# Expert hidden-activation transpose moved from TensorE through PSUM to 32×32 VectorE block transposes, with the down-projection weight layout changed to match

A Trainium2 kernel in raw Bass, reviewed for correctness before it was run.

## The reference

~~~python
import math
import jax, jax.numpy as jnp
from jax import lax
import numpy as np
D_MODEL = 1024
BATCH = 1
SEQ = 512
DEPTH = 1
CHUNK = 64
Q_BLOCK = 128
D_PLE = 256
EPS = 1e-6
RET_HEADS = 4
RET_DK = 128
RET_DV = 128
RET_QK_WIDTH = RET_HEADS * RET_DK
RET_WIDTH = RET_HEADS * RET_DV
DIFF_HEADS = 4
DIFF_DH = 64
DIFF_DV = 2 * DIFF_DH
DIFF_QK_WIDTH = DIFF_HEADS * 2 * DIFF_DH
DIFF_WIDTH = DIFF_HEADS * DIFF_DV
MIX_WIDTH = RET_WIDTH + DIFF_WIDTH
IN_SPLITS = (RET_QK_WIDTH, RET_QK_WIDTH, RET_WIDTH, RET_WIDTH, DIFF_QK_WIDTH, DIFF_QK_WIDTH, DIFF_WIDTH)
IN_COLS = sum(IN_SPLITS)
N_GROUPS = 4
EXPERTS_PER_GROUP = 4
N_EXPERTS = N_GROUPS * EXPERTS_PER_GROUP
TOP_K_INNER = 2
D_EXPERT = 512
kernel_name = "hybrid_retention_diffattn_hmoe_ple"
def rmsnorm(x, g):
    xf = x.astype(jnp.float32)
    y = xf * lax.rsqrt(jnp.mean(xf * xf, axis=-1, keepdims=True) + EPS)
    return (y * g.astype(jnp.float32)).astype(x.dtype)
def retention(q, k, v, g):
    B, S, _ = q.shape
    nc = S // CHUNK
    dt = q.dtype
    f32 = jnp.float32
    def to_chunks(t, d):
        return t.astype(f32).reshape(B, nc, CHUNK, RET_HEADS, d).transpose(0, 1, 3, 2, 4)
    qc = to_chunks(q, RET_DK)
    kc = to_chunks(k, RET_DK) * (RET_DK ** -0.5)
    vc = to_chunks(v, RET_DV)
    log_g = jnp.log1p(-jnp.exp2(-5.0 - jnp.arange(RET_HEADS, dtype=f32)))
    pos = jnp.arange(CHUNK, dtype=f32)
    rel = pos[:, None] - pos[None, :]
    intra_decay = jnp.where(rel >= 0, jnp.exp(log_g[:, None, None] * jnp.maximum(rel, 0.0)), 0.0)
    q_decay = jnp.exp(log_g[:, None] * (pos + 1.0))
    k_decay = jnp.exp(log_g[:, None] * (CHUNK - 1.0 - pos))
    chunk_decay = jnp.exp(log_g * CHUNK)
    scores = jnp.einsum('bnhtd,bnhsd->bnhts', qc, kc) * intra_decay
    intra = jnp.einsum('bnhts,bnhse->bnhte', scores, vc)
    kv = jnp.einsum('bnhsd,bnhse->nbhde', kc * k_decay[:, :, None], vc)
    def step(state, kv_n):
        return chunk_decay[None, :, None, None] * state + kv_n, state
    _, prev = lax.scan(step, jnp.zeros((B, RET_HEADS, RET_DK, RET_DV), f32), kv)
    cross = jnp.einsum('bnhtd,nbhde->bnhte', qc * q_decay[:, :, None], prev)
    o = intra + cross
    o = o * lax.rsqrt(jnp.mean(o * o, axis=-1, keepdims=True) + EPS)
    o = o.transpose(0, 1, 3, 2, 4).reshape(B, S, RET_WIDTH)
    return (jax.nn.silu(g.astype(f32)) * o).astype(dt)
def diff_attention(q, k, v, lam, subln_g, lam_init):
    B, S, _ = q.shape
    nb = S // Q_BLOCK
    dt = q.dtype
    f32 = jnp.float32
    qh = q.astype(f32).reshape(B, S, DIFF_HEADS, 2, DIFF_DH) * (DIFF_DH ** -0.5)
    kh = k.astype(f32).reshape(B, S, DIFF_HEADS, 2, DIFF_DH)
    vh = v.astype(f32).reshape(B, S, DIFF_HEADS, DIFF_DV)
    qb = qh.reshape(B, nb, Q_BLOCK, DIFF_HEADS, 2, DIFF_DH).transpose(1, 0, 2, 3, 4, 5)
    slopes = jnp.exp2(-8.0 * jnp.arange(1, DIFF_HEADS + 1, dtype=f32) / DIFF_HEADS)
    key_pos = jnp.arange(S)
    def block(args):
        q_blk, start = args
        q_pos = start + jnp.arange(Q_BLOCK)
        s = jnp.einsum('bqhcd,bkhcd->bchqk', q_blk, kh)
        dist = jnp.abs(q_pos[:, None] - key_pos[None, :]).astype(f32)
        allowed = (key_pos[None, :] // CHUNK) <= (q_pos[:, None] // CHUNK)
        s = jnp.where(allowed, s - slopes[:, None, None] * dist, -jnp.inf)
        a = jax.nn.softmax(s, axis=-1)
        w = a[:, 0] - lam * a[:, 1]
        return jnp.einsum('bhqk,bkhe->bqhe', w, vh)
    o = lax.map(block, (qb, jnp.arange(nb) * Q_BLOCK))
    o = o.transpose(1, 0, 2, 3, 4).reshape(B, S, DIFF_HEADS, DIFF_DV)
    o = o * lax.rsqrt(jnp.mean(o * o, axis=-1, keepdims=True) + EPS) * subln_g.astype(f32)
    o = o * (1.0 - lam_init)
    return o.reshape(B, S, DIFF_WIDTH).astype(dt)
def hierarchical_moe(h, w_rg, b_rg, w_re, b_re, w_gate, w_up, w_down):
    B, S, D = h.shape
    f32 = jnp.float32
    t = h.reshape(B * S, D)
    lg = (t @ w_rg).astype(f32) + b_rg.astype(f32)
    g_idx = jnp.argmax(lg, axis=-1)
    g_w = jnp.take_along_axis(jax.nn.softmax(lg, axis=-1), g_idx[:, None], axis=-1)
    le = ((t @ w_re).astype(f32) + b_re.astype(f32)).reshape(-1, N_GROUPS, EXPERTS_PER_GROUP)
    le_sel = jnp.take_along_axis(le, g_idx[:, None, None], axis=1)[:, 0]
    top_v, top_i = lax.top_k(le_sel, TOP_K_INNER)
    top_w = jax.nn.softmax(top_v, axis=-1) * g_w
    w_in_group = jnp.sum(jax.nn.one_hot(top_i, EXPERTS_PER_GROUP, dtype=f32) * top_w[..., None], axis=1)
    combine = jax.nn.one_hot(g_idx, N_GROUPS, dtype=f32)[:, :, None] * w_in_group[:, None, :]
    combine = combine.reshape(-1, N_EXPERTS).astype(h.dtype)
    out = jnp.zeros_like(t)
    for gi in range(N_GROUPS):
        sl = slice(gi * EXPERTS_PER_GROUP, (gi + 1) * EXPERTS_PER_GROUP)
        hid = jax.nn.silu(jnp.einsum('td,edf->etf', t, w_gate[sl])) * jnp.einsum('td,edf->etf', t, w_up[sl])
        hid = hid * combine[:, sl].T[:, :, None]
        out = out + jnp.einsum('etf,efd->td', hid, w_down[sl])
    return out.reshape(B, S, D)
def setup_inputs(seed: int = 0) -> dict:
    key = jax.random.key(seed)
    ks = jax.random.split(key, 24)
    f32 = jnp.float32
    nrm = lambda k, shape, s: jax.random.normal(k, shape, f32) * s
    gain = lambda k, shape: 1.0 + 0.01 * jax.random.normal(k, shape, f32)
    return {
        "x": nrm(ks[0], (BATCH, SEQ, D_MODEL), 1.0),
        "p": nrm(ks[1], (DEPTH, BATCH, SEQ, D_PLE), 1.0),
        "norm_mix": gain(ks[2], (DEPTH, D_MODEL)),
        "w_in": nrm(ks[3], (DEPTH, D_MODEL, IN_COLS), D_MODEL ** -0.5),
        "lam_q1": nrm(ks[4], (DEPTH, DIFF_DH), 0.1),
        "lam_k1": nrm(ks[5], (DEPTH, DIFF_DH), 0.1),
        "lam_q2": nrm(ks[6], (DEPTH, DIFF_DH), 0.1),
        "lam_k2": nrm(ks[7], (DEPTH, DIFF_DH), 0.1),
        "diff_subln": gain(ks[8], (DEPTH, DIFF_DV)),
        "w_out": nrm(ks[9], (DEPTH, MIX_WIDTH, D_MODEL), MIX_WIDTH ** -0.5),
        "norm_ffn": gain(ks[10], (DEPTH, D_MODEL)),
        "w_router_group": nrm(ks[11], (DEPTH, D_MODEL, N_GROUPS), D_MODEL ** -0.5),
        "b_router_group": nrm(ks[12], (DEPTH, N_GROUPS), 0.01),
        "w_router_expert": nrm(ks[13], (DEPTH, D_MODEL, N_EXPERTS), D_MODEL ** -0.5),
        "b_router_expert": nrm(ks[14], (DEPTH, N_EXPERTS), 0.01),
        "w_gate": nrm(ks[15], (DEPTH, N_EXPERTS, D_MODEL, D_EXPERT), D_MODEL ** -0.5),
        "w_up": nrm(ks[16], (DEPTH, N_EXPERTS, D_MODEL, D_EXPERT), D_MODEL ** -0.5),
        "w_down": nrm(ks[17], (DEPTH, N_EXPERTS, D_EXPERT, D_MODEL), D_EXPERT ** -0.5),
        "norm_ple": gain(ks[18], (DEPTH, D_MODEL)),
        "w_ple_gate": nrm(ks[19], (DEPTH, D_MODEL, D_MODEL), D_MODEL ** -0.5),
        "w_ple_proj": nrm(ks[20], (DEPTH, D_PLE, D_MODEL), D_PLE ** -0.5),
        "norm_final": gain(ks[21], (D_MODEL,)),
    }
def reference(x, p, norm_mix, w_in, lam_q1, lam_k1, lam_q2, lam_k2, diff_subln, w_out,
              norm_ffn, w_router_group, b_router_group, w_router_expert, b_router_expert,
              w_gate, w_up, w_down, norm_ple, w_ple_gate, w_ple_proj, norm_final):
    f32 = jnp.float32
    for i in range(DEPTH):
        h = rmsnorm(x, norm_mix[i])
        proj = h @ w_in[i]
        rq, rk, rv, rg, dq, dk, dv = jnp.split(proj, np.cumsum(IN_SPLITS)[:-1].tolist(), axis=-1)
        lam_init = 0.8 - 0.6 * math.exp(-0.3 * i)
        lam = (jnp.exp(jnp.sum(lam_q1[i].astype(f32) * lam_k1[i].astype(f32)))
               - jnp.exp(jnp.sum(lam_q2[i].astype(f32) * lam_k2[i].astype(f32))) + lam_init)
        mix = jnp.concatenate([retention(rq, rk, rv, rg),
                               diff_attention(dq, dk, dv, lam, diff_subln[i], lam_init)], axis=-1)
        x = x + mix @ w_out[i]
        h = rmsnorm(x, norm_ffn[i])
        x = x + hierarchical_moe(h, w_router_group[i], b_router_group[i], w_router_expert[i],
                                 b_router_expert[i], w_gate[i], w_up[i], w_down[i])
        gate = jax.nn.sigmoid(rmsnorm(x, norm_ple[i]) @ w_ple_gate[i])
        x = x + gate * (p[i] @ w_ple_proj[i])
    return rmsnorm(x, norm_final)
_drawn_inputs = setup_inputs
def setup_inputs(seed=0):
    import zlib
    import numpy as np
    out = dict(_drawn_inputs(seed))
    spreads = {}
    factors = {'norm_mix': 3.078,
     'lam_k1': 3.126,
     'lam_q2': 3.169,
     'diff_subln': 8.0,
     'norm_ffn': 5.287,
     'b_router_group': 7.957,
     'b_router_expert': 5.427,
     'norm_ple': 8.0,
     'norm_final': 5.483}
    for name, (base, spread) in spreads.items():
        noise = np.random.default_rng([zlib.crc32(name.encode()), seed]).standard_normal(out[name].shape)
        drawn = base * np.exp(spread * noise) if base else spread * noise
        out[name] = __import__('jax').numpy.asarray(drawn.astype(out[name].dtype))
    for name, factor in factors.items():
        out[name] = (out[name] * factor).astype(out[name].dtype)
    return out
~~~

## The kernel before

This version passed the check below.

Parts that the change does not touch are left out, as marked.

~~~python
from contextlib import ExitStack
import numpy as np
import concourse.bass as bass
from concourse import mybir
F32 = mybir.dt.float32
F32R = mybir.dt.float32r
I32 = mybir.dt.int32
U32 = mybir.dt.uint32
ALU = mybir.AluOpType
ACT = mybir.ActivationFunctionType
X = mybir.AxisListType.X
P = 128
SEQ, D = 512, 1024
NT = SEQ // P
KD = D // P
CHUNK = 64
HEADS = 4
DK = 128
EPS = 1e-6
LAM_INIT = 0.2
D_PLE = 256
N_GROUPS, PER_GROUP, N_EXPERTS, D_EXPERT = 4, 4, 16, 512
TOP_K = 2
NR = N_GROUPS + N_EXPERTS
BLK = 64
GRP = 32
ROW_BUFS = 2
LOADS_0 = 8
LOADS_1 = 64
GROUP = 6
MAX_GROUPS = (TOP_K * SEQ - N_EXPERTS) // GRP + N_EXPERTS
MAX_BLOCKS = GROUP * (-(-(MAX_GROUPS // 2) // GROUP)) + 1
TABLE = MAX_BLOCKS + 3
GROUPS = 2 * TABLE
QUADS = P // GRP
SMALL = 2 * P + 4 + 64 + GROUPS + 5 + P + 16 + 2
HALF = D // 2
N_PAIRS = TOP_K * SEQ
UC = 256
QKV = 512
PARTS = [3072, 2048, 2560, 0, 512, 1024, 1536]
DV, DQ, DKEY, RQ, RK, RV, RG = range(7)
IN_UNITS = 2 * len(PARTS)
OUT_UNITS = D // UC
UNITS = IN_UNITS + OUT_UNITS
NATURAL = (DV, RV, RG)
MASKED = -1e30
ROUND = 1.5 * 2.0 ** 23
ROUND_GRP = ROUND * GRP
RING = 3
PROJ_BANKS = 3
WARM_UP = 24
# ... lines 53 to 109 left out
MIX_ROWS = [4, 5, 6, 7, 0, 1, 2, 3]
def over_blocks(engine, total, step, ahead=0, group=GROUP):
    with engine.Fori(0, (MAX_BLOCKS - 1) // group) as turn:
        def guarded(k):
            b = group * turn + (1 + k)
            with engine.If(b + ahead < total):
                step(b, k, turn)
                if k + 1 < group:
                    guarded(k + 1)
        guarded(0)
def shape_constants():
# ... lines 121 to 131 left out
    k, i, tok = np.arange(TOP_K)[None, :, None], np.arange(NT)[None, None, :], s[:, :, None]
    src = np.broadcast_to(QUADS * (P * i + tok - SEQ), (P, TOP_K, NT))
    dst = np.broadcast_to(2 * (SEQ * k + P * i + tok - N_PAIRS), (P, TOP_K, NT))
    small = np.concatenate([
        np.eye(P),
        (s < np.arange(P)[None, :]).astype(float),
        np.tile(np.arange(PER_GROUP), (P, 1)),
        np.tile(np.arange(2 * 32) * GRP, (P, 1)),
        np.tile(np.arange(GROUPS) * GRP + ROUND_GRP, (P, 1)),
        np.tile(np.arange(RING, N_EXPERTS, RING), (P, 1)),
        np.tile(-(np.arange(P) % GRP), (P, 1)),
        np.stack([src, dst], 3).reshape(P, -1),
        np.concatenate([s // GRP + QUADS * SEQ, s // BLK + 2 * N_PAIRS], 1),
    ], 1).astype(np.float32)
    return decay.reshape(P, -1), bias.reshape(P, -1), small
def trunk(nc, x, p, norm_mix, w_in, lam_q1, lam_k1, lam_q2, lam_k2, diff_subln, w_out, norm_ffn,
          w_rg, b_rg, w_re, b_re, w_gate, w_up, w_down, norm_ple, w_ple_gate, w_ple_proj,
          norm_final, decay_tab, bias_tab, small_tab, out):
    ctx = ExitStack()
    with ctx:
        K = 1024
        base = -(-nc.sbuf_base // 32) * 32
        def at(name, kb, shape, dt=F32):
            return nc.alloc_sbuf_tensor_at(name, shape, dt, offset=base + int(kb * K))
        w_raw = [at(f"w_raw{i}", 8 * i, [P, KD, UC]) for i in range(2)]
        w_hi = [at(f"w_hi{i}", 16 + 8 * i, [P, KD, UC], F32R) for i in range(2)]
        w_lo = [at(f"w_lo{i}", 32 + 8 * i, [P, KD, UC], F32R) for i in range(2)]
        h2 = at("h2", 0, [P, NT, D])
        hT_hi = at("hT_hi", 48, [P, KD, SEQ], F32R)
        hT_lo = at("hT_lo", 108, [P, KD, SEQ], F32R)
        dkT = at("dkT", 64, [P, HEADS, SEQ])
        dv = at("dv", 72, [P, NT, QKV])
        mix_r = [at(f"mix_r{i}", 48 + 8 * i, [P, HEADS, SEQ], F32R) for i in range(2)]
        mix_d = [at(f"mix_d{i}", 64 + 8 * i, [P, HEADS, SEQ], F32R) for i in range(2)]
        pT = at("pT", 48, [P, D_PLE // P, SEQ])
        ple_proj = at("ple_proj", 56, [P, D_PLE // P, D])
        p_sb = at("p_sb", 16, [P, NT, D_PLE])
        rows = [at(f"rows{i}", 64 + 2 * i, [P, 2, D // QUADS]) for i in range(ROW_BUFS)]
        rowsT = at("rowsT", 68, [P, KD, BLK])
        silu_g = at("silu_g", 70, [P, UC])
        hid = at("hid", 71, [P, UC])
        hidT = at("hidT", 72, [P, 2, 2, BLK])
        y_blk = [at(f"y_blk{i}", kb, [P, D // 2]) for i, kb in enumerate((73, 76, 101.25))]
        out_sb = at("out_sb", 76, [P, D])
        xr = at("xr", 80, [P, NT, D])
        small = at("small", 96, [P, SMALL])
        widths = [P, P, PER_GROUP, 2 * 32, GROUPS, (N_EXPERTS - 1) // RING, P, 4 * NT, 2]
        starts = [sum(widths[:n]) for n in range(len(widths))]
        assert sum(widths) == SMALL
        (ident, tri, iota4, first_slots, grp_marks, iota_ring, minus_slot, pair_rows,
         row_offset) = [small[:, a:a + w] for a, w in zip(starts, widths)]
        subln_b = at("subln_b", 98.25, [P, P])
        ones = at("ones", 98.75, [P, P])
        gffn = at("gffn", 99.25, [P, D])
        w_r = at("w_r", 103.25, [P, KD, NR])
        cur = [104.0]
        def tiny(name, shape, dt=F32):
            n = int(np.prod(shape[1:])) * 4
            t = at(name, cur[0], shape, dt)
            cur[0] += -(-n // 32) * 32 / K
            assert cur[0] <= 107.75
            return t
        gffn_k = tiny("gffn_k", [P, KD])
        gple = tiny("gple", [P, KD])
        b_r = tiny("b_r", [P, NR])
        warm = tiny("warm", [P, 1])
        ssqh = tiny("ssqh", [P, 2 * HEADS, NT])
# ... lines 199 to 241 left out
        A = [at(f"A{i}", 180 + 4 * i, [P, 2, SEQ]) for i in range(2)]
        W = [at(f"W{i}", 188 + 0.5 * (i * (i + 1) // 2), [P, P * (i + 1)]) for i in range(NT)]
# ... lines 244 to 250 left out
        RING_AT = [107.75, 155.75, 0]
        ring_gu = [at(f"ring_gu{i}", RING_AT[i], [P, 2, KD, D_EXPERT]) for i in range(RING)]
        ring_dn = [at(f"ring_dn{i}", RING_AT[i] + 32, [P, D_EXPERT // P, D]) for i in range(RING)]
        x1T = [at(f"x1T{i}", 203.75 + i, [P, 2, P]) for i in range(2)]
        r0 = [76.0]
# ... lines 256 to 284 left out
        E = at("E", 42, [P, 2, NT, 4, 4])
# ... lines 286 to 291 left out
        cum = at("cum", 44, [P, 1 + N_EXPERTS])
        slots = at("slots", 44.25, [P, NT, 16])
        slot_e = at("slot_e", 44.5, [P, 2, NT, 16])
        slot_f = at("slot_f", 45, [P, 2, NT])
        blk_r = at("blk_r", 45.125, [P, 2 * NT])
        in_blk = at("in_blk", 45.25, [P, 2 * NT])
        blk_oh = at("blk_oh", 100.5, [P, 2 * NT, GROUPS])
        blk_rows = at("blk_rows", 68, [P, 2, 2 * NT, GROUPS])
        slot_oh = at("slot_oh", 203.75, [P, 2 * NT, P])
        grp_ge = at("grp_ge", 40, [1, 2 * MAX_BLOCKS, 16])
        grp_e = at("grp_e", 46, [1, 2 * MAX_BLOCKS])
        grp_rge = at("grp_rge", 43.25, [1, 2 * MAX_BLOCKS, 5])
        grp_q = at("grp_q", 46.25, [1, 2 * MAX_BLOCKS])
        code = [at(f"code{i}", 46.5 + 0.125 * i, [1, MAX_BLOCKS]) for i in range(2)]
        steps_f = at("steps_f", 45.75, [1, N_EXPERTS])
        steps_r = at("steps_r", 45.875, [1, N_EXPERTS])
        h2_rows = nc.dram_tensor("h2_rows", [QUADS * (SEQ + 1), D // QUADS], F32, kind="Internal").ap()
        y_rows = nc.dram_tensor("y_rows", [2 * N_PAIRS + 2, HALF], F32, kind="Internal").ap()
        bank = [ctx.enter_context(nc.psum_tensor(f"bank{i}", [P, 512], F32)) for i in range(8)]
        b_proj = [bank[0], bank[1], bank[7]]
        b_score = bank[2:6]
        b_o = bank[6]
        b_rank = bank[5]
        b_rows = [b_rank[:, P:P + GROUPS], b_o[:, P:P + GROUPS]]
        b_ple = [bank[n] for n in (4, 5, 6, 7, 0, 1, 4, 5)]
        b_gu, b_dn, b_hT = bank[0], bank[1], bank[3]
        b_gate = [bank[0:2], bank[6:8]]
        def sem(name):
            return ctx.enter_context(nc.semaphore(name))
        s_x = [sem(f"x_loaded{i}") for i in range(NT)]
        s_ident = sem("identity_loaded")
        s_gmix = sem("mix_gain_loaded")
        s_const = sem("constants_loaded")
        s_late = sem("late_constants_loaded")
        s_tab = sem("tables_loaded")
        s_lam = sem("lambda_vectors_loaded")
        s_raw = [sem(f"unit_loaded{i}") for i in range(2)]
        s_h2 = sem("h2_stored")
        s_gu = [[sem(f"gate_up_loaded{i}_{half}") for half in range(2)] for i in range(RING)]
        s_dn = [sem(f"down_loaded{i}") for i in range(RING)]
        s_pple = sem("ple_input_loaded")
        s_proj = sem("ple_projection_loaded")
        s_plegate = sem("ple_gate_loaded")
        s_rows = [sem(f"block_rows_loaded{i}") for i in range(ROW_BUFS)]
        s_ystored = sem("block_out_stored")
        s_gather = [sem(f"expert_rows_gathered{i}") for i in range(NT)]
        s_out = sem("out_stored")
        dve_chain = sem("dve_chain")
        act_chain = sem("act_chain")
        memsets = sem("memsets_done")
        column_ready = sem("table_column_ready")
# ... lines 343 to 378 left out
        rms2_ready = sem("x1_rms_ready")
        h2_ready = sem("h2_ready")
        x1_T = sem("x1_transposed")
        x1T_ready = sem("x1T_ready")
        wr_ready = sem("router_weights_scaled")
        lg_done = sem("logits_done")
        gsub_ready = sem("group_logits_shifted")
        gexp_ready = sem("group_exp_ready")
        vd_ready = sem("expert_logit_gap_ready")
        ve_ready = sem("expert_exp_ready")
        member_ready = sem("members_ready")
        rank_done = sem("ranks_ready")
        slot_oh_ready = sem("slot_one_hots_ready")
        rows_done = sem("slot_rows_summed")
        rows_ready = sem("slot_rows_ready")
        table_ready = sem("block_tables_ready")
        p_T = sem("p_transposed")
        pT_ready = sem("pT_ready")
        ple_done = sem("ple_product_ready")
        ple_ready = sem("ple_evacuated")
        xT_ready = sem("rowsT_ready")
        gu_half_done = sem("gate_up_first_half_done")
        gu_done = sem("gate_up_done")
        sg_ready = sem("silu_ready")
        hid_ready = sem("hidden_ready")
        hT_done = sem("hidden_transposed")
        hidT_ready = sem("hiddenT_ready")
        dn_done = sem("down_done")
        dn_bank_free = sem("down_bank_free")
        y_ready = sem("block_out_ready")
        pg_hi = sem("ple_gate_hi_ready")
        pg_lo = sem("ple_gate_lo_ready")
        x2_ready = sem("x2_ready")
        rms3_ready = sem("x2_rms_ready")
        x2_T = sem("x2_transposed")
        rstd3_ready = sem("x2_rstd_ready")
        x3_sq = sem("x3_squares_ready")
        sum4_ready = sem("x3_sum_ready")
        x2_hi = sem("x2_hi_ready")
        x2_lo = sem("x2_lo_ready")
        gate_done = sem("ple_gate_logits_ready")
        gate_ready = sem("ple_gate_ready")
        x3_ready = sem("x3_ready")
        rms4_ready = sem("x3_rms_ready")
        res_ready = sem("result_ready")
        def mix_of(part, q):
            return (mix_d if q < HEADS else mix_r)[part][:, q % HEADS, :]
        def o_of(n):
            return (dqT if n < HEADS else rqT)[:, n % HEADS, :].rearrange("p (t c) -> p t c", t=NT)
        P1_OUTS = outs_before(IN_UNITS)
        block = ctx.enter_context(nc.Block())
        @block.sync
        def _(sp):
# ... lines 432 to 456 left out
                sp.dma_start(lamv[:, n, :], v.rearrange("(o n) -> o n", o=1).to_broadcast([P, 64])).then_inc(s_lam, 16)
            sp.dma_start(subln_b[:], diff_subln.rearrange("(o n) -> o n", o=1).to_broadcast([P, P])).then_inc(s_late, 16)
            sp.dma_start(gple[:], norm_ple.rearrange("(k p) -> p k", p=P),
                         allow_slow_non_contiguous=True).then_inc(s_late, 16)
            sp.dma_start(gffn_k[:], norm_ffn.rearrange("(k p) -> p k", p=P),
                         allow_slow_non_contiguous=True).then_inc(s_late, 16)
            sp.dma_start(gffn[:], norm_ffn.rearrange("(o n) -> o n", o=1).to_broadcast([P, D])).then_inc(s_late, 16)
            sp.dma_start(w_r[:, :, 0:N_GROUPS], w_rg.rearrange("(k p) n -> p k n", p=P)).then_inc(s_late, 16)
            sp.dma_start(w_r[:, :, N_GROUPS:NR], w_re.rearrange("(k p) n -> p k n", p=P)).then_inc(s_late, 16)
            sp.dma_start(b_r[:, 0:N_GROUPS], b_rg.rearrange("(o n) -> o n", o=1).to_broadcast([P, N_GROUPS])).then_inc(s_late, 16)
            sp.dma_start(b_r[:, N_GROUPS:NR], b_re.rearrange("(o n) -> o n", o=1).to_broadcast([P, N_EXPERTS])).then_inc(s_late, 16)
            load_unit(2)
            load_unit(3)
            sp.dma_start(bias[:], bias_tab.rearrange("p (h t) -> p h t", h=HEADS)).then_inc(s_tab, 16)
            sp.dma_start(decay[:], decay_tab.rearrange("p (h t) -> p h t", h=HEADS)).then_inc(s_tab, 16)
            for u in range(4, UNITS):
                load_unit(u)
            sp.wait_ge(mix_lo, 2 * HEADS)
            sp.wait_ge(mix_hi, 2 * HEADS)
            def load_gu(e, slot, half):
                ks = slice(half * KD // 2, (half + 1) * KD // 2)
                for n, w in enumerate((w_gate, w_up)):
                    src = w[bass.ds(e, 1)].rearrange("o (p h j) f -> p (o h) j f", p=P, h=2)
                    sp.dma_start(ring_gu[slot][:, n, ks, :], src[:, half]).then_inc(s_gu[slot][half], 16)
            def load_dn(e, slot):
                sp.dma_start(ring_dn[slot][:].rearrange("p (q j) n -> p q j n", q=2),
                             w_down[bass.ds(e, 1)].rearrange("o (q p j) n -> p (o q) j n", p=P, q=2)).then_inc(s_dn[slot], 16)
            for e in range(2):
                load_gu(e, e, 0)
                load_gu(e, e, 1)
                load_dn(e, e)
            sp.wait_ge(x1_add, NT * (OUT_UNITS - 1))
            sp.dma_start(p_sb[:], p.rearrange("(t p) c -> p t c", p=P)).then_inc(s_pple, 16)
            sp.dma_start(h2_rows[QUADS * SEQ:].rearrange("r (a c) -> (r a) c", c=BLK),
                         small_tab[BLK:BLK + D // BLK, 0:BLK]).then_inc(s_h2, 16)
            for i in range(NT):
                sp.wait_ge(h2_ready, i + 1)
                sp.dma_start(h2_rows[QUADS * P * i:QUADS * P * (i + 1)].rearrange("(p c) x -> p (c x)", c=QUADS),
                             h2[:, i, :]).then_inc(s_h2, 16)
            sp.wait_ge(s_h2, 16 * (NT + 1))
            sp.wait_ge(p_T, D_PLE // P)
            load_gu(2, 2, 0)
            load_gu(2, 2, 1)
            sp.wait_ge(table_ready, 1)
            for buf in range(ROW_BUFS):
                sp.wait_ge(s_rows[buf], 32)
            load_dn(2, 2)
            sp.dma_start(gfin[:], norm_final.rearrange("(o n) -> o n", o=1).to_broadcast([P, D])).then_inc(s_plegate, 16)
            sp.wait_ge(x1_add, NT * OUT_UNITS)
            sp.dma_start(ple_proj[:], w_ple_proj.rearrange("(k p) n -> p k n", p=P)).then_inc(s_proj, 16)
            def blocks_through(e):
                return sp.value_load(cum_i[0:1, bass.ds(e, 1)], min_val=1, max_val=MAX_BLOCKS)
            def reload_gu(e, slot):
                used = blocks_through(e - RING)
                sp.wait_ge(gu_half_done, used)
                load_gu(e, slot, 0)
                sp.wait_ge(gu_done, used)
                load_gu(e, slot, 1)
            def reload_dn(e, slot):
                sp.wait_ge(dn_done, blocks_through(e - RING))
                load_dn(e, slot)
            reload_gu(RING, 0)
            with sp.Fori(0, N_EXPERTS // RING - 1) as turn:
# ... lines 520 to 537 left out
        def _(pool):
# ... lines 539 to 545 left out
            def columns(now, table, b, n):
                c = slice(n * b, n * b + n) if isinstance(b, int) else bass.ds(n * b, n)
                pool.tensor_copy(now[:], table[:, c]).then_inc(column_ready, 1)
            def gather(buf, table, first):
                pool.sem_inc(gathers_begun, 1)
                for g in range(2):
                    rows_of = bass.IndirectOffsetOnAxis(ap=table[:, first + g:first + g + 1].bitcast(U32), axis=0)
                    pool.indirect_dma_start(out=rows[buf][:, g, :], out_offset=None, in_=h2_rows,
                                            in_offset=rows_of).then_inc(s_rows[buf], 16)
# ... lines 555 to 558 left out
            def scatter(b, buf, n_columns):
# ... lines 560 to 563 left out
                pool.sem_inc(scatters_begun, 1)
                rows_of = bass.IndirectOffsetOnAxis(ap=dst_now[buf][:].bitcast(U32), axis=0)
                pool.indirect_dma_start(out=y_rows, out_offset=rows_of, in_=y_blk[buf][:],
                                        in_offset=None).then_inc(s_ystored, 16)
            for b in range(ROW_BUFS):
                gather(b, src_row, 2 * b)
            pool.wait_ge(rows_ready, 2)
            total = pool.value_load(cum_i[0:1, N_EXPERTS - 1:N_EXPERTS], min_val=N_EXPERTS // 2, max_val=MAX_BLOCKS)
            pool.wait_ge(xT_ready, 1)
            gather_by_column(ROW_BUFS, 0, ROW_BUFS, 1)
            def step(b, k, turn):
                pool.wait_ge(xT_ready, b + 1)
                gather_by_column(b + ROW_BUFS, (1 + k) % ROW_BUFS, k % 3, 2 * b)
                scatter(b - 1, k % 2, 2 * b + 1)
            over_blocks(pool, total, step)
            scatter(total - 1, 2, 2 * total)
        @block.scalar
        def _(act):
# ... lines 582 to 713 left out
            act.wait_ge(table_ready, 1)
            total = act.value_load(cum_i[0:1, N_EXPERTS - 1:N_EXPERTS], min_val=N_EXPERTS // 2, max_val=MAX_BLOCKS)
            def silu(b):
                act.wait_ge(gu_done, b + 1)
                nc.scalar.activation(silu_g[:], b_gu[:, 0:UC], ACT.Silu).then_inc(sg_ready, 1)
            link(nc.scalar.activation(warm[:], eps[:], ACT.Silu))
            silu(0)
            def step(b, k, turn):
                act.wait_ge(hid_ready, b)
                silu(b)
            over_blocks(act, total, step)
            act.wait_ge(s_plegate, 32)
            act.wait_ge(dn_done, act.value_load(cum_i[0:1, N_EXPERTS - 2:N_EXPERTS - 1], min_val=1, max_val=MAX_BLOCKS))
# ... lines 727 to 764 left out
        def _(dve):
            chain = [0]
            V = nc.vector
# ... lines 768 to 771 left out
            def route():
# ... lines 773 to 811 left out
                dve.wait_ge(rank_done, 1)
                link(V.tensor_scalar(nb_r[:], b_rank[:, NT * 16:NT * 16 + 16], GRP / 2 - 0.5, ROUND_GRP, ALU.add, ALU.add))
                link(V.tensor_scalar(nb[:, 1:], nb_r[:], -ROUND_GRP, float(GRP), ALU.add, ALU.max))
                link(V.tensor_tensor_scan(cum[:], one17[:], nb[:], 0.0, ALU.mult, ALU.add))
                link(V.tensor_tensor(slots[:], b_rank[:, 0:NT * 16].rearrange("p (t e) -> p t e", t=NT),
# ... lines 817 to 825 left out
                def rows_in_blocks(w):
                    return V.tensor_tensor(blk_rows[:, w], blk_oh[:], wide(rows_of_pair[:, w], GROUPS), ALU.mult)
                link(V.tensor_scalar(blk_r[:], pairs, 0.5 - GRP / 2, ROUND_GRP, ALU.add, ALU.add))
                V.scalar_tensor_tensor(in_blk[:], blk_r[:], -ROUND_GRP, pairs, ALU.add, ALU.subtract)
                link(V.tensor_tensor(blk_oh[:], wide(blk_r[:], GROUPS), all_pairs(grp_marks), ALU.is_equal))
                rows_in_blocks(0)
                V.tensor_tensor(slot_oh[:], wide(in_blk[:], P), all_pairs(minus_slot), ALU.is_equal).then_inc(slot_oh_ready, 1)
                rows_in_blocks(1).then_inc(slot_oh_ready, 1)
                link(V.tensor_scalar(steps_f[:], cum[0:1, 1:], 0.5 / GRP, 0.25, ALU.mult, ALU.add))
                link(V.tensor_scalar(steps_r[:], steps_f[:], ROUND, None, ALU.add))
                V.tensor_scalar(cum_i[:, 0:N_EXPERTS], steps_r[:], -ROUND, None, ALU.add)
# ... lines 837 to 843 left out
                of_group = b_rows[1].rearrange("p (b g) -> p b g", g=2)
                for c in range(QUADS):
                    quad = slice(c * GRP, (c + 1) * GRP)
                    last = V.tensor_scalar(dst_row[quad], of_group[quad, :, c % 2], row_offset[quad, 1:2], None, ALU.add)
                last.then_inc(rows_ready, 1)
# ... lines 849 to 978 left out
                elif step == "norm":
                    head_norm(n)
                elif step == "mixT":
                    mix_split_lo(n)
            for u in range(OUT_UNITS):
                for i in range(NT):
                    m = NT * u + i
                    dve.wait_ge(proj_done, P1_OUTS + m + 1)
                    part = xr[:, i, u * UC:(u + 1) * UC]
                    V.tensor_tensor(part, b_proj[(P1_OUTS + m) % PROJ_BANKS][:, 0:UC], part, ALU.add).then_inc(x1_add, 1)
                    if u == OUT_UNITS - 1:
                        dve.wait_ge(x1_sq, m + 1)
                        V.tensor_reduce(sum2[:, i:i + 1], ssq2[:, i, :], X, ALU.add).then_inc(sum2_ready, 1)
                        dve.wait_ge(rms2_ready, i + 1)
                        link(V.reciprocal(rstd2[:, i:i + 1], rms2[:, i:i + 1]))
                        V.scalar_tensor_tensor(h2[:, i, :], xr[:, i, :], rstd2[:, i:i + 1], gffn[:], ALU.mult,
                                               ALU.mult).then_inc(h2_ready, 1)
                if u < 2:
                    split_lo(IN_UNITS + 2 + u)
            route()
            total = dve.value_load(cum_i[0:1, N_EXPERTS - 1:N_EXPERTS], min_val=N_EXPERTS // 2, max_val=MAX_BLOCKS)
            dve.sem_inc(y_ready, 1)
            def hidden(b):
                dve.wait_ge(sg_ready, b + 1)
                V.tensor_tensor(hid[:], silu_g[:], b_gu[:, UC:2 * UC], ALU.mult).then_inc(hid_ready, 1)
            def hiddenT(b):
                dve.wait_ge(hT_done, b + 1)
                V.tensor_copy(hidT[:], b_hT[:, 0:256].rearrange("p (j q t) -> p j q t", j=2, q=2)).then_inc(hidT_ready, 1)
            last_block = dve.value_load(cum_i[0:1, N_EXPERTS:], min_val=N_EXPERTS // 2 - 1, max_val=MAX_BLOCKS - 1)
            def evacuate_y(b, buf, fresh=False):
                dve.wait_ge(dn_done, b + 1)
                if not fresh:
                    dve.wait_ge(s_ystored, 16 * b)
                V.tensor_copy(y_blk[buf][:], b_dn[:]).then_inc(y_ready, 1)
            def rows_turned(b, buf, loads):
                dve.wait_ge(s_rows[buf], 32 * loads)
                if not isinstance(b, int) or b:
                    dve.wait_ge(gu_done, b)
                V.transpose(rowsT[:].rearrange("p k (g s) -> p g k s", g=2),
                            rows[buf][:].rearrange("p g (d k) -> p g k d", k=KD)).then_inc(xT_ready, 1)
            rows_turned(0, 0, 1)
            rows_turned(1, 1, 1)
            hidden(0)
            for b in range(2):
                hiddenT(b)
                rows_turned(b + 2, b, 2)
                hidden(b + 1)
                evacuate_y(b, b, fresh=True)
            def step(b, k, turn):
                hiddenT(b + 1)
                rows_turned(b + 3, k % 2, (GROUP // 2) * turn + (k + 4) // 2 + 1)
                hidden(b + 2)
                evacuate_y(b + 1, k % 2)
            over_blocks(dve, total, step, ahead=2)
            def split_gate(pieces):
                for n in pieces:
                    k, q = n // 2, n % 2
                    dve.wait_ge(pg_hi, n + 1)
                    V.scalar_tensor_tensor(ple_lo[q][:, k, :], ple_gate_raw[:, k, q * HALF:(q + 1) * HALF],
                                           gple[:, k:k + 1], ple_hi[q][:, k, :].bitcast(F32), ALU.mult,
                                           ALU.subtract).then_inc(pg_lo, 1)
            hiddenT(last_block)
            evacuate_y(last_block, 2, fresh=True)
            split_gate(range(2 * KD))
            def stage6_a(i):
                dve.wait_ge(s_gather[i], 16 * TOP_K)
                link(V.scalar_tensor_tensor(xr[:, i, :], yg[i][0][:], w_top[0][:, i:i + 1], xr[:, i, :], ALU.mult, ALU.add))
                V.scalar_tensor_tensor(xr[:, i, :], yg[i][1][:], w_top[1][:, i:i + 1], xr[:, i, :], ALU.mult,
                                       ALU.add).then_inc(x2_ready, 1)
            def stage6_split(i):
                dve.wait_ge(x2_hi, i + 1)
                for q in range(2):
                    last = V.tensor_tensor(x2T_lo[i % 2][:, 4 * q:4 * q + 4, :],
                                           b_score[2 * (i % 2) + q][:].rearrange("p (k t) -> p k t", k=4),
                                           x2T_hi[i % 2][:, 4 * q:4 * q + 4, :].bitcast(F32), ALU.subtract)
                last.then_inc(x2_lo, 1)
                dve.wait_ge(rms3_ready, i + 1)
                V.reciprocal(rstd3[:, i:i + 1], rms3[:, i:i + 1]).then_inc(rstd3_ready, 1)
            def stage6_b(i):
                for q in range(2):
                    half = slice(q * HALF, (q + 1) * HALF)
                    dve.wait_ge(gate_ready, 2 * i + q + 1)
                    link(V.tensor_tensor(yg[i][0][:, half], yg[i][0][:, half], ple[:, i, half], ALU.mult))
                    V.tensor_tensor(xr[:, i, half], xr[:, i, half], yg[i][0][:, half], ALU.add).then_inc(x3_ready, 1)
                dve.wait_ge(x3_sq, 2 * i + 2)
                V.tensor_tensor(sum4[:, i:i + 1], ssq4[:, i, 0:1], ssq4[:, i, 1:2], ALU.add).then_inc(sum4_ready, 1)
                dve.wait_ge(rms4_ready, i + 1)
# ... lines 1066 to 1072 left out
            for buf in range(ROW_BUFS):
                dve.wait_ge(s_rows[buf], 32 * ((total + (2 * ROW_BUFS - 1 - buf)) // ROW_BUFS))
            stage6_a(0)
            stage6_split(0)
# ... lines 1077 to 1085 left out
        def _(pe):
            T = nc.tensor
# ... lines 1088 to 1097 left out
            def xn_transpose(i):
# ... lines 1099 to 1101 left out
                for k in range(KD):
                    last = T.transpose(b_score[2 * (i % 2) + k // 4][:, (k % 4) * P:(k % 4 + 1) * P],
                                       xn[i % 2][:, k * P:(k + 1) * P], ident)
                last.then_inc(xn_T, 1)
            def unit_part(u, j):
# ... lines 1107 to 1135 left out
            def probs_transpose(h):
                pe.wait_ge(score_evac, NT * (h + 1))
                for i in range(NT):
                    pe.wait_ge(w_ready, NT * h + i + 1)
                    for j in range(i + 1):
                        last = T.transpose(b_score[j][:, i * P:(i + 1) * P], W[i][:, j * P:(j + 1) * P], ident)
                last.then_inc(wT_done, 1)
            def head_product(n):
# ... lines 1144 to 1168 left out
            def mix_transpose(q, n_ret):
# ... lines 1170 to 1173 left out
                for i in range(NT):
                    last = T.transpose(b_score[q % 4][:, i * P:(i + 1) * P], o_of(q)[:, i, :], ident)
                last.then_inc(mixT_done, 1)
            def out_part(m, chunks):
# ... lines 1178 to 1224 left out
            def x1_transpose(m):
# ... lines 1226 to 1229 left out
                for c in range(2):
                    k = 2 * u + c
                    last = T.transpose(b_score[m % 4][:, c * P:(c + 1) * P], xr[:, i, k * P:(k + 1) * P], ident)
                last.then_inc(x1_T, 1)
            def logits(m):
# ... lines 1235 to 1262 left out
            for c in range(D_PLE // P):
                for t in range(NT):
                    last = T.transpose(b_score[c][:, t * P:(t + 1) * P], p_sb[:, t, c * P:(c + 1) * P], ident)
                last.then_inc(p_T, 1)
            pe.wait_ge(member_ready, 1)
# ... lines 1268 to 1277 left out
            pe.wait_ge(table_ready, 1)
            total = pe.value_load(cum_i[0:1, N_EXPERTS - 1:N_EXPERTS], min_val=N_EXPERTS // 2, max_val=MAX_BLOCKS)
            ANY = [(0, 0), (0, 1), (1, 1), (1, 2), (2, 2), (2, 0)]
            def step_code(b):
                code = pe.value_load(blk_code[0:1, bass.ds(b, 1)], min_val=LOADS_0 + LOADS_1, max_val=8 * LOADS_1 - 1)
                return code % LOADS_0, [code // LOADS_0 % (LOADS_1 // LOADS_0), code // LOADS_1]
            def in_slots(b, products, pairs):
# ... lines 1285 to 1290 left out
                    with pe.If(pair < 2 * rest[0][0] + (rest[0][0] != rest[0][1])):
                        one_of(first)
                    with pe.Else():
                        one_of(rest)
                one_of(pairs)
            def column_tiles(slots):
                if slots[0] == slots[1]:
                    return [(q, 0, BLK, slots[0]) for q in range(2)]
                return [(q, g * GRP, GRP, slots[g]) for g in range(2) for q in range(2)]
            def gate_up(b, pairs=ANY):
                def products(slots, loads):
                    pe.wait_ge(xT_ready, b + 1)
                    for k in range(KD):
                        if k % (KD // 2) == 0:
                            pe.wait_ge(s_gu[slots[0]][k // (KD // 2)], 32 * loads[0])
                            if slots[1] != slots[0]:
                                pe.wait_ge(s_gu[slots[1]][k // (KD // 2)], 32 * loads[1])
                        for q, t, n, s in column_tiles(slots):
                            last = T.matmul(b_gu[q * BLK + t:q * BLK + t + n, :], rowsT[:, k, t:t + n],
                                            ring_gu[s][:, :, k, q * UC:(q + 1) * UC],
                                            start=(k == 0), stop=(k == KD - 1))
                        if k == KD // 2 - 1:
                            last.then_inc(gu_half_done, 1)
                    last.then_inc(gu_done, 1)
                in_slots(b, products, pairs)
            def hidden_transpose(b):
                pe.wait_ge(hid_ready, b + 1)
                for j in range(2):
                    last = T.transpose(b_hT[:, j * P:(j + 1) * P], hid[:, j::2], ident)
                last.then_inc(hT_done, 1)
            def down(b, pairs=ANY):
                def products(slots, loads):
                    pe.wait_ge(hidT_ready, b + 1)
                    pe.wait_ge(y_ready, b + 1)
                    pe.wait_ge(s_dn[slots[0]], 16 * loads[0])
                    if slots[1] != slots[0]:
                        pe.wait_ge(s_dn[slots[1]], 16 * loads[1])
                    for kf in range(D_EXPERT // P):
                        for q, t, n, s in column_tiles(slots):
                            last = T.matmul(b_dn[q * BLK + t:q * BLK + t + n, :], hidT[:, kf % 2, kf // 2, t:t + n],
                                            ring_dn[s][:, kf, q * (D // 2):(q + 1) * (D // 2)],
                                            start=(kf == 0), stop=(kf == D_EXPERT // P - 1))
                    last.then_inc(dn_done, 1)
                in_slots(b, products, pairs)
            gate_up(0, pairs=[(0, 0), (0, 1)])
            def step(b, k, turn):
                hidden_transpose(b - 1)
                gate_up(b)
                down(b - 1)
            over_blocks(pe, total, step, group=1)
            hidden_transpose(total - 1)
            down(total - 1, pairs=[(0, 0), (2, 0)])
            def ple_product(n):
                t, q = n // 2, n % 2
                if n == 5:
                    pe.wait_ge(y_ready, total + 1)
                if n >= 6:
                    pe.wait_ge(ple_ready, n - 5)
                for c in range(D_PLE // P):
                    last = T.matmul(b_ple[n][:], pT[:, c, t * P:(t + 1) * P], ple_proj[:, c, q * HALF:(q + 1) * HALF],
                                    start=(c == 0), stop=(c == D_PLE // P - 1))
                last.then_inc(ple_done, 1)
            pe.wait_ge(s_proj, 16)
            for n in range(2 * NT):
                ple_product(n)
            def x2_transpose(i):
                pe.wait_ge(x2_ready, i + 1)
                if i >= 2:
                    pe.wait_ge(x2_lo, i - 1)
                for k in range(KD):
                    last = T.transpose(b_score[2 * (i % 2) + k // 4][:, (k % 4) * P:(k % 4 + 1) * P],
                                       xr[:, i, k * P:(k + 1) * P], ident)
                last.then_inc(x2_T, 1)
            x2_transpose(0)
            for i in range(NT):
                pe.wait_ge(x2_hi, i + 1)
# ... lines 1367 to 1376 left out
_INS = ["x", "p", "norm_mix", "w_in", "lam_q1", "lam_k1", "lam_q2", "lam_k2", "diff_subln", "w_out", "norm_ffn",
        "w_router_group", "b_router_group", "w_router_expert", "b_router_expert", "w_gate", "w_up", "w_down",
        "norm_ple", "w_ple_gate", "w_ple_proj", "norm_final"]
_LEADING = {"x": 1, "p": 2, "norm_final": 0}
def kernel(**inputs):
# ... lines 1382 to 1385 left out
    for name in _INS:
# ... lines 1387 to 1389 left out
        args.append(nc.dram_tensor(f"in_{name}", a.shape, mybir.dt.from_np(a.dtype), kind="ExternalInput").ap())
    for name, a in zip(("decay", "bias", "small"), shape_constants()):
        arrays[f"const_{name}"] = a
        args.append(nc.dram_tensor(f"const_{name}", a.shape, F32, kind="ExternalInput").ap())
    args.append(nc.dram_tensor("out", (SEQ, D), F32, kind="ExternalOutput").ap())
# ... lines 1395 to 1398 left out
~~~

## The change

The hidden activations of each expert block were transposed by TensorE into a PSUM bank and then copied to SBUF by VectorE. This version transposes them directly from SBUF to SBUF on VectorE in 32×32 blocks, which removes two TensorE transposes, a PSUM bank and one semaphore handshake per block. The feature order that the block transposes produce is `4*p + j`, so the down weights are loaded as `(p j)`, giving each partition one contiguous run. TensorE keeps an explicit wait on `hid_ready` before it overwrites the gate/up bank.

~~~diff
--- before.py
+++ after.py
@@ -169,9 +169,9 @@
         rows = [at(f"rows{i}", 64 + 2 * i, [P, 2, D // QUADS]) for i in range(ROW_BUFS)]
         rowsT = at("rowsT", 68, [P, KD, BLK])
         silu_g = at("silu_g", 70, [P, UC])
         hid = at("hid", 71, [P, UC])
-        hidT = at("hidT", 72, [P, 2, 2, BLK])
+        hidT = at("hidT", 72, [P, D_EXPERT // P, BLK])
         y_blk = [at(f"y_blk{i}", kb, [P, D // 2]) for i, kb in enumerate((73, 76, 101.25))]
         out_sb = at("out_sb", 76, [P, D])
         xr = at("xr", 80, [P, NT, D])
         small = at("small", 96, [P, SMALL])
@@ -313,9 +313,9 @@
         b_o = bank[6]
         b_rank = bank[5]
         b_rows = [b_rank[:, P:P + GROUPS], b_o[:, P:P + GROUPS]]
         b_ple = [bank[n] for n in (4, 5, 6, 7, 0, 1, 4, 5)]
-        b_gu, b_dn, b_hT = bank[0], bank[1], bank[3]
+        b_gu, b_dn = bank[0], bank[1]
         b_gate = [bank[0:2], bank[6:8]]
         def sem(name):
             return ctx.enter_context(nc.semaphore(name))
         s_x = [sem(f"x_loaded{i}") for i in range(NT)]
@@ -400,9 +400,8 @@
         gu_half_done = sem("gate_up_first_half_done")
         gu_done = sem("gate_up_done")
         sg_ready = sem("silu_ready")
         hid_ready = sem("hidden_ready")
-        hT_done = sem("hidden_transposed")
         hidT_ready = sem("hiddenT_ready")
         dn_done = sem("down_done")
         dn_bank_free = sem("down_bank_free")
         y_ready = sem("block_out_ready")
@@ -478,10 +477,10 @@
                 for n, w in enumerate((w_gate, w_up)):
                     src = w[bass.ds(e, 1)].rearrange("o (p h j) f -> p (o h) j f", p=P, h=2)
                     sp.dma_start(ring_gu[slot][:, n, ks, :], src[:, half]).then_inc(s_gu[slot][half], 16)
             def load_dn(e, slot):
-                sp.dma_start(ring_dn[slot][:].rearrange("p (q j) n -> p q j n", q=2),
-                             w_down[bass.ds(e, 1)].rearrange("o (q p j) n -> p (o q) j n", p=P, q=2)).then_inc(s_dn[slot], 16)
+                sp.dma_start(ring_dn[slot][:],
+                             w_down[bass.ds(e, 1)].rearrange("o (p j) n -> p (o j) n", p=P)).then_inc(s_dn[slot], 16)
             for e in range(2):
                 load_gu(e, e, 0)
                 load_gu(e, e, 1)
                 load_dn(e, e)
@@ -1000,11 +999,16 @@
             dve.sem_inc(y_ready, 1)
             def hidden(b):
                 dve.wait_ge(sg_ready, b + 1)
                 V.tensor_tensor(hid[:], silu_g[:], b_gu[:, UC:2 * UC], ALU.mult).then_inc(hid_ready, 1)
-            def hiddenT(b):
-                dve.wait_ge(hT_done, b + 1)
-                V.tensor_copy(hidT[:], b_hT[:, 0:256].rearrange("p (j q t) -> p j q t", j=2, q=2)).then_inc(hidT_ready, 1)
+            def hidden_turned(b):
+                dve.wait_ge(hid_ready, b + 1)
+                for c in range(QUADS):
+                    q, g = divmod(c, 2)
+                    for h in range(2):
+                        last = V.transpose(hidT[(2 * q + h) * GRP:(2 * q + h + 1) * GRP, :, g * GRP:(g + 1) * GRP],
+                                           hid[c * GRP:(c + 1) * GRP, h * P:(h + 1) * P].rearrange("p (d m) -> p m d", m=4))
+                last.then_inc(hidT_ready, 1)
             last_block = dve.value_load(cum_i[0:1, N_EXPERTS:], min_val=N_EXPERTS // 2 - 1, max_val=MAX_BLOCKS - 1)
             def evacuate_y(b, buf, fresh=False):
                 dve.wait_ge(dn_done, b + 1)
                 if not fresh:
@@ -1018,27 +1022,27 @@
                             rows[buf][:].rearrange("p g (d k) -> p g k d", k=KD)).then_inc(xT_ready, 1)
             rows_turned(0, 0, 1)
             rows_turned(1, 1, 1)
             hidden(0)
+            hidden_turned(0)
             for b in range(2):
-                hiddenT(b)
                 rows_turned(b + 2, b, 2)
                 hidden(b + 1)
                 evacuate_y(b, b, fresh=True)
+                hidden_turned(b + 1)
             def step(b, k, turn):
-                hiddenT(b + 1)
                 rows_turned(b + 3, k % 2, (GROUP // 2) * turn + (k + 4) // 2 + 1)
                 hidden(b + 2)
                 evacuate_y(b + 1, k % 2)
+                hidden_turned(b + 2)
             over_blocks(dve, total, step, ahead=2)
             def split_gate(pieces):
                 for n in pieces:
                     k, q = n // 2, n % 2
                     dve.wait_ge(pg_hi, n + 1)
                     V.scalar_tensor_tensor(ple_lo[q][:, k, :], ple_gate_raw[:, k, q * HALF:(q + 1) * HALF],
                                            gple[:, k:k + 1], ple_hi[q][:, k, :].bitcast(F32), ALU.mult,
                                            ALU.subtract).then_inc(pg_lo, 1)
-            hiddenT(last_block)
             evacuate_y(last_block, 2, fresh=True)
             split_gate(range(2 * KD))
             def stage6_a(i):
                 dve.wait_ge(s_gather[i], 16 * TOP_K)
@@ -1312,13 +1316,8 @@
                         if k == KD // 2 - 1:
                             last.then_inc(gu_half_done, 1)
                     last.then_inc(gu_done, 1)
                 in_slots(b, products, pairs)
-            def hidden_transpose(b):
-                pe.wait_ge(hid_ready, b + 1)
-                for j in range(2):
-                    last = T.transpose(b_hT[:, j * P:(j + 1) * P], hid[:, j::2], ident)
-                last.then_inc(hT_done, 1)
             def down(b, pairs=ANY):
                 def products(slots, loads):
                     pe.wait_ge(hidT_ready, b + 1)
                     pe.wait_ge(y_ready, b + 1)
@@ -1326,20 +1325,19 @@
                     if slots[1] != slots[0]:
                         pe.wait_ge(s_dn[slots[1]], 16 * loads[1])
                     for kf in range(D_EXPERT // P):
                         for q, t, n, s in column_tiles(slots):
-                            last = T.matmul(b_dn[q * BLK + t:q * BLK + t + n, :], hidT[:, kf % 2, kf // 2, t:t + n],
+                            last = T.matmul(b_dn[q * BLK + t:q * BLK + t + n, :], hidT[:, kf, t:t + n],
                                             ring_dn[s][:, kf, q * (D // 2):(q + 1) * (D // 2)],
                                             start=(kf == 0), stop=(kf == D_EXPERT // P - 1))
                     last.then_inc(dn_done, 1)
                 in_slots(b, products, pairs)
             gate_up(0, pairs=[(0, 0), (0, 1)])
             def step(b, k, turn):
-                hidden_transpose(b - 1)
+                pe.wait_ge(hid_ready, b)
                 gate_up(b)
                 down(b - 1)
             over_blocks(pe, total, step, group=1)
-            hidden_transpose(total - 1)
             down(total - 1, pairs=[(0, 0), (2, 0)])
             def ple_product(n):
                 t, q = n // 2, n % 2
                 if n == 5:
~~~

## The check

The check is the build for the chip, then a run in the instruction-level simulator with its race detector on. The run must end, and the outputs must be finite and agree with the reference within bounds. The ways it can end:

A. it passes
B. a data race: two accesses to the same memory (SBUF, PSUM or DRAM) that nothing orders, a PSUM bank conflict among them
C. a semaphore race: a wait that different increments can meet, or an increment or clear that is not ordered with a wait and can change what the wait sees
D. deadlock or hang: instructions wait on each other for ever, whether the build finds the cycle, the simulator stops, or the run times out
E. NaN or inf turns up in an output or on the way
F. wrong values: finite, but they differ from the reference by more than the check allows
G. a read of memory that was never written or still holds another tile's data, or an access out of bounds
H. the build refuses the kernel: no space, an operand or instruction that the hardware rules do not allow, or a check of the builder such as low-precision accumulation
I. the chip stops the program with an error

## The review, before the run

**Feature mapping.** This is the place where a wrong-value fault would hide.
- `hid` holds token `g*32+t'` of feature half `q` on partition `c*32+t'`, with `c = 2q+g`. Its column is `h*128 + 4d + m`.
- `rearrange("p (d m) -> p m d", m=4)` gives four blocks with 32 values of `d` innermost. A block transpose writes `out[d, m, t'] = in[t', m, d]`.
- The output partition is `p = (2q+h)*32 + d`. The feature is `256q + 128h + 4d + m = 4p + m`.
- The load `"o (p j) n -> p (o j) n"` puts row `4p + j` at `ring_dn[p, j]`, and `down` pairs `hidT[:, kf, ...]` with `ring_dn[s][:, kf, ...]`. These agree.
- The unchanged `rows_turned` depends on the same block rule (feature `8p + k`), so the meaning of `V.transpose` on multi-dimensional patterns is already exercised.

**Coverage.** `(q, g, h)` takes all eight combinations, so all four partition quadrants and both token halves of `hidT` are written. Its size stays 1 KiB at offset 72, below `y_blk[0]` at 73.

**`hid` on VectorE.** The read after write is closed by `dve.wait_ge(hid_ready, b + 1)`. The write after read is `hidden(b+1)` over the reads of `hidden_turned(b)`. Only VectorE's program order covers it, since `sg_ready` and `gu_done` do not imply the transposes. A later in-order instruction's writes follow an earlier one's reads, so this should hold.

**`hidT`.**
- TensorE reads it after `pe.wait_ge(hidT_ready, b + 1)`. The increment sits on the last of eight in-order transposes, the same pattern as `stage6_split`.
- Reuse: `hidden_turned(b+2)` follows `evacuate_y(b+1)`, which waited `dn_done >= b+2`, so `down(b+1)` has finished reading. The prologue has the same order.

**`b_gu`.** `gate_up(b)` must not overwrite the bank before `hidden(b-1)` reads it. The new `pe.wait_ge(hid_ready, b)` replaces the wait that was inside `hidden_transpose(b-1)`. After the last block TensorE has no direct `hid_ready` wait. `down(total-1)` waits `hidT_ready >= total`, which VectorE posts after `hidden(total-1)`. `ple_product(4)` on bank 0 is therefore ordered.

**Counts.** `total >= 8`. The prologue turns blocks 0, 1 and 2. The loop covers `b = 1..total-3` and turns 3 to `total-1`. Removing `hiddenT(last_block)` is right, and `hidT_ready` ends at `total`. `y_ready` and `dn_done` keep their counts.

**Deadlock.** VectorE's order is the old one with the step boundary shifted: the turn was first in the next step and is now last in this one. `down(b+1)` needs `hidden_turned(b+1)` and `gate_up(b+2)` needs `rows_turned(b+2)`. Both belong to the previous VectorE trip. The scatter wait in `evacuate_y` does not depend on the turn.

**DMA.** `(o j)` merges a size-1 dimension of unequal stride, exactly as `(o h)` does in `load_gu`. Each partition gets a 16 KiB run, the outer size is 128, and one increment of 16 per load is unchanged.

**Hardware rules.** The transposes use 32 partitions starting at 0, 32, 64 or 96, fp32, with equal `[32, 4, 32]` shapes. For `c` = 1 or 2 one of the two output quadrants differs from the input quadrant, and likewise for 0 and 3. The Trainium skill's VectorE page describes a quadrant hang only behind an instruction with two SBUF tensor inputs in different quadrants. These have one input, and `hidden` takes its second from PSUM.

**Removed names.** `b_hT`, `hT_done`, `hiddenT` and `hidden_transpose` have no remaining use in the code shown.

**Numerics.** The same fp32 products are summed in a permuted order, which is harmless.

**Least trusted place:** `hidden_turned`, for its cross-quadrant output and for the reuse of `hid` on program order alone.

A 87%, B 4%, C 1%, D 1%, E 1%, F 2%, G 1%, H 3%, I 0%

Forecast: A

## The result

The version failed with a data race.

~~~text
RaceCondition: Single-core race (core 0)
WRITE(hid_71) without proper synchronization with prior op READ(hid_71) which is DVE instruction #339, but this WRITE is only synchronized with DVE instructions through #338.
Prior Instruction I-2118 : DVE StreamTranspose wait:S[hidden_ready]>=1 out=[dt.float32@hidT_72_set:[[256, 32], [64, 4], [1, 32]]] in=[dt.float32@hid_71_set:[[256, 32], [1, 4], [4, 32]]] 
Current Instruction I-2130 : DVE TensorTensor wait:S[silu_ready]>=2 out=[dt.float32@hid_71_set:[[256, 128], [1, 256]]] in=[dt.float32@silu_g_70_set:[[256, 128], [1, 256]], dt.float32@bank0_set+256:[[512, 128], [1, 256]]] op=AluOpType.mult  update:S[hidden_ready]++1
~~~

## The repair

A later version passed the same check. Against the failing version:

~~~diff
--- before.py
+++ after.py
@@ -993,18 +993,20 @@
                         V.scalar_tensor_tensor(h2[:, i, :], xr[:, i, :], rstd2[:, i:i + 1], gffn[:], ALU.mult,
                                                ALU.mult).then_inc(h2_ready, 1)
                 if u < 2:
                     split_lo(IN_UNITS + 2 + u)
             route()
             total = dve.value_load(cum_i[0:1, N_EXPERTS - 1:N_EXPERTS], min_val=N_EXPERTS // 2, max_val=MAX_BLOCKS)
             dve.sem_inc(y_ready, 1)
             def hidden(b):
                 dve.wait_ge(sg_ready, b + 1)
+                if not isinstance(b, int) or b:
+                    dve.wait_ge(hidT_ready, b)
                 V.tensor_tensor(hid[:], silu_g[:], b_gu[:, UC:2 * UC], ALU.mult).then_inc(hid_ready, 1)
             def hidden_turned(b):
                 dve.wait_ge(hid_ready, b + 1)
                 for c in range(QUADS):
                     q, g = divmod(c, 2)
                     for h in range(2):
                         last = V.transpose(hidT[(2 * q + h) * GRP:(2 * q + h + 1) * GRP, :, g * GRP:(g + 1) * GRP],
                                            hid[c * GRP:(c + 1) * GRP, h * P:(h + 1) * P].rearrange("p (d m) -> p m d", m=4))
                 last.then_inc(hidT_ready, 1)
~~~

## Why

The fault is an unordered write after read on `hid`, with VectorE on both sides. `hidden_turned(b)` reads `hid` in eight block transposes. `hidden(b + 1)` then overwrites `hid` with `V.tensor_tensor(hid[:], silu_g[:], b_gu[:, UC:2 * UC], ALU.mult)`. No wait between them covers the transposes.

In the version before, the reader of `hid` was TensorE. `hiddenT(b)` stood before `hidden(b + 1)` in VectorE's code and began with `dve.wait_ge(hT_done, b + 1)`. That wait delivered the transposed data, and it also told VectorE that TensorE had finished reading `hid`. The change deleted it and put nothing in its place to guard the overwrite.

The two printed instructions can be placed.
- `wait:S[hidden_ready]>=1` on the StreamTranspose comes from `dve.wait_ge(hid_ready, b + 1)` with `b = 0`. Neither operand has an offset, so this is the transpose with `c = 0`, `h = 0` of `hidden_turned(0)`.
- `wait:S[silu_ready]>=2` on the TensorTensor comes from `dve.wait_ge(sg_ready, b + 1)` with `b = 1`, which is `hidden(1)` in the prologue.

To the checker, what `hidden(1)` knows about VectorE's own progress came through semaphores. The chain behind `sg_ready >= 2` is `silu(1)`, which waited `hid_ready >= 1` and `gu_done >= 2`, and `gate_up(1)`, which stands after `pe.wait_ge(hid_ready, 1)`. The transposes' own wait is also `hid_ready >= 1`. All of these reach back to `hidden(0)` and no further. That fits "synchronized with DVE instructions through #338" if #338 is `hidden(0)`, the VectorE instruction just before the transposes. The message does not print #338.

The transposes' own completion mark is `hidT_ready`. TensorE waits for it in `down(0)`, and VectorE learns of that through `dn_done` in `evacuate_y(0)`. That call stands after `hidden(1)`.

The loop has the same hole. `hidden(n)` is released by `gate_up(n)`, which follows `down(n - 2)` on TensorE, and `down(n - 2)` waited `hidT_ready >= n - 1`. So `hidden(n)` is ordered after `hidden_turned(n - 2)` but not after `hidden_turned(n - 1)`, the transposes that read the values about to be overwritten. The check stopped at the first case, so the loop cases were not reported.

The repair adds two lines to `hidden`: `if not isinstance(b, int) or b:` and `dve.wait_ge(hidT_ready, b)`. `hidT_ready` reaches `b` when the last transpose of `hidden_turned(b - 1)` completes. The checker counts VectorE completion as a prefix ("through #338"), so the last of the eight covers the other seven. The wait cannot hang, because `hidden_turned(b - 1)` stands earlier in VectorE's code than `hidden(b)`. The `if` only skips block 0, which has no earlier transpose to wait for.

This is a real completion wait on the reader, so it cures the missing order and does not merely silence the check. The repair touches nothing else. The feature order, the `w_down` load, the deleted PSUM bank and TensorE's `pe.wait_ge(hid_ready, b)` stayed as they were and passed, so they have no part in the fault.

The evidence does not settle whether the failing version would also have given right values in the simulator, since the run stopped at the race.

## On a chip

Harm is unlikely here, but no chip run is shown. `rows_turned` always stands between the transposes and the next `hidden`; it starts at partition 0, while the last transpose reads and writes at partition 96, so by the Trainium skill's VectorE page (its model of held instructions) it would start only when all earlier Vector instructions had finished. The page gives this as a model, and the wrong data it reports as measured between two Vector instructions with no semaphore comes from reads after writes, not writes after reads.

## The review in hindsight

The review found the exact pair: "The write after read is `hidden(b+1)` over the reads of `hidden_turned(b)`. Only VectorE's program order covers it, since `sg_ready` and `gu_done` do not imply the transposes." That is the fault. The step that went wrong is the next one: "A later in-order instruction's writes follow an earlier one's reads, so this should hold." It assumed without checking that the race detector accepts program order within one engine, and B received only 4%.

The code gave reason to doubt this. `hidden_turned` begins with `dve.wait_ge(hid_ready, b + 1)`, a wait by VectorE on an increment that VectorE itself posts. `link` wraps many dependent VectorE operations. The first shows, and the second together with the semaphore `dve_chain` suggests (the body of `link` is left out), a kernel that orders same-engine dependencies with semaphores. The review accepted the first as the closing line for the read after write, then asked for nothing equal for the write after read.

The diff also showed a loss. The deleted `dve.wait_ge(hT_done, b + 1)` stood before `hidden(b + 1)` and had ordered that overwrite in the version that passed. Asking what took over each duty of that wait would have left this one unfilled.

The remaining findings (feature order, counts, deadlock, hardware rules) agree with the later pass.

## What to carry to other kernels

When a buffer's reader moves onto the engine that also writes it, list every order the deleted cross-engine wait carried, and find a new line for each. The wait that delivered the result may also have been the only guard on the next overwrite. Under this race detector program order on VectorE did not order a write after a read; it wanted a semaphore chain reaching the reader's completion, or an explicit drain. In the version that passed, a wait on the reader's own completion semaphore before the overwrite supplied it; check that the increment sits on the last of the reads and that the awaited count is that read's.
